# A change to a kernel

A Trainium2 kernel in Tile. Each change is traced through the code before it is run; then its result is given, and at the end why.

## The inputs

From the reference program:

~~~python
D_MODEL = 1024
BATCH = 1
SEQ = 512
DEPTH = 2
N_A_LAYERS = DEPTH // 2
N_B_LAYERS = DEPTH - N_A_LAYERS
EXPAND = 2
D_A = EXPAND * D_MODEL
POOL_WINDOWS = (2, 4, 8, 16)
N_POOL_GROUPS = len(POOL_WINDOWS)
POOL_GW = D_A // N_POOL_GROUPS
ATTN_PAIRS = ((128, 1), (512, 4), (2048, 16))
N_GROUPS = len(ATTN_PAIRS)
N_HEADS = 16
HEAD_DIM = D_MODEL // N_HEADS
D_B = N_HEADS * HEAD_DIM
BLK = 128
DN_ALPHA = (2 * DEPTH) ** 0.25
DN_BETA = (8 * DEPTH) ** -0.25
LN_EPS = 1e-5
NEG_INF = -1e30
DEPTH_2 = 1
MIX_W = 1024
CONV_K = 3
CONV_GROUPS = 8
HEAD_DIM_2 = 64
N_KV = 4
HPG = N_HEADS // N_KV
KV_W = N_KV * HEAD_DIM_2
L_CMP = 32
STRIDE_CMP = 16
CMP_HIDDEN = 128
L_SEL = 64
N_SEL_BLOCKS = 16
WINDOW = 512
Q_BLOCK = 16
CHUNK = 128
GM_GROUPS = 8
GM_GW = MIX_W // GM_GROUPS
N_BRANCH = 3
EPS = 1e-6
NEG = -1e30
A_OFF = 0
A_COLS = 4 * MIX_W
B_OFF = A_OFF + A_COLS
B_COLS = 2 * MIX_W + 6 * KV_W + 3 * N_HEADS
C_OFF = B_OFF + B_COLS
C_COLS = 3 * MIX_W
G_OFF = C_OFF + C_COLS
def setup_inputs(seed=0):
    out = dict(first_inputs(seed))
    for name, value in second_inputs(seed + 1).items():
        if name != "x":
            out[name + "_2"] = value
    for name, value in third_inputs(seed + 2).items():
        if name != "x":
            out[name + "_3"] = value
    return out
def setup_inputs(seed=0):
    import zlib
    import numpy as np
    out = dict(_drawn_inputs(seed))
    spreads = {}
    factors = {'norm2_w_3': 3.184}
    for name, (base, spread) in spreads.items():
        noise = np.random.default_rng([zlib.crc32(name.encode()), seed]).standard_normal(out[name].shape)
        drawn = base * np.exp(spread * noise) if base else spread * noise
        out[name] = __import__('jax').numpy.asarray(drawn.astype(out[name].dtype))
    for name, factor in factors.items():
        out[name] = (out[name] * factor).astype(out[name].dtype)
    return out
~~~

## The kernel

This version passes the check below. Parts that the changes do not touch are left out, as marked.

~~~python
import math
from contextlib import ExitStack
import numpy as np
import concourse.bass as bass
import concourse.tile as tile
from concourse import mybir
F32 = mybir.dt.float32
F32R = mybir.dt.float32r
I32 = mybir.dt.int32
U8 = mybir.dt.uint8
AF = mybir.ActivationFunctionType
ALU = mybir.AluOpType
AX = mybir.AxisListType
PSUM = bass.MemoryType.PSUM
P = 128
S = 512
D = 1024
NT = S // P
KT = D // P
ALPHA = 4.0 ** 0.25
LN_EPS = 1e-5
EPS = 1e-6
NEG = -1e30
POOL_W = (2, 4, 8, 16)
SLOPES_1 = [[2.0 ** (-8.0 * (g * 16 + h + 1) / 48) for h in range(16)] for g in range(3)]
# ... lines 26 to 34 left out
class K:
    def __init__(self, ctx, tc, I):
        self.tc, self.nc, self.I = tc, tc.nc, I
        self.tasks, self.cols = [], {}
        ep = ctx.enter_context
        self.const = ep(tc.tile_pool(name="const", bufs=1))
        self.wp = ep(tc.tile_pool(name="wp", bufs=3))
        self.big = ep(tc.tile_pool(name="big", bufs=6))
        self.wk = ep(tc.tile_pool(name="wk", bufs=2))
        self.sm = ep(tc.tile_pool(name="sm", bufs=3))
        self.mmp = ep(tc.tile_pool(name="mmp", bufs=3, space=PSUM))
        self.sp = ep(tc.tile_pool(name="sp", bufs=2, space=PSUM))
        self.tp = ep(tc.tile_pool(name="tp", bufs=2, space=PSUM))
        self.op = ep(tc.tile_pool(name="op", bufs=1, space=PSUM))
        self.dr = ep(tc.tile_pool(name="dr", bufs=1, space=bass.MemoryType.DRAM))
    def b16(self, dt=F32, shape=(P, KT, S), name="b"):
        return self.big.tile(list(shape), dt, name=name, tag="b16")
    def f(self, name, shape=(P, S), dt=F32):
        return self.wk.tile(list(shape), dt, name=name, tag="f", bufs=8)
    def qt(self, name, shape=(P, S), dt=F32):
        return self.wk.tile(list(shape), dt, name=name, tag="q", bufs=2)
    def a(self, name, shape=(P, S), dt=F32):
        return self.wk.tile(list(shape), dt, name=name, tag="a", bufs=6)
    def x4(self, name, shape=(P, D), dt=F32):
        return self.wk.tile(list(shape), dt, name=name, tag="x4", bufs=6)
    def small(self, shape, tag="sm", dt=F32, bufs=None):
        return self.sm.tile(list(shape), dt, name=tag, tag=tag, bufs=bufs)
    def mm(self, shape=(P, S), name="mm"):
        return self.mmp.tile(list(shape), F32, name=name, tag="mm")
    def ps_s(self, shape=(P, S)):
        return self.sp.tile(list(shape), F32, name="S", tag="S")
    def ps_t(self, shape=(P, NT, P)):
        return self.tp.tile(list(shape), F32, name="T", tag="T")
    def ps_o(self, shape=(P, S)):
        return self.op.tile(list(shape), F32, name="O", tag="O")
    def col(self, name, shape):
        t = self.const.tile(list(shape), F32, name=name)
# ... lines 72 to 78 stand in the diff
        t = self.x4("row", (P, n))
        self.nc.sync.dma_start(out=t, in_=bass.AP(tensor=ap.tensor, offset=ap.offset, ap=[[0, P], [1, n]]))
        return t
    def wraw(self, src, kt, n):
        r = self.wp.tile([P, kt, n], F32, name="wr", tag="wr", bufs=3)
        self.nc.sync.dma_start(out=r, in_=src)
        return r
    def w(self, src, kt, n=P):
        with self.tc.high_priority():
            r = self.wraw(src, kt, n)
            h = self.wp.tile([P, kt, n], F32R, name="wh", tag="wh")
            l = self.wp.tile([P, kt, n], F32R, name="wl", tag="wl")
            self.nc.scalar.activation(h, r, AF.Copy)
            self.nc.vector.tensor_sub(l, r, h.bitcast(F32))
        return h, l
    def split(self, hi, lo, src):
        self.nc.scalar.activation(hi, src, AF.Copy)
        self.nc.vector.tensor_sub(lo, src, hi.bitcast(F32))
    def prod_a(self, ps, w, x, kt, first=True, last=True, tok=slice(0, S), k0=0):
        mm = self.nc.tensor.matmul
        (wh, wl), (xh, xl) = w, x
        for k in range(kt):
            mm(ps, lhsT=wh[:, k], rhs=xh[:, k0 + k, tok], start=first and k == 0, stop=False)
            mm(ps, lhsT=wh[:, k], rhs=xl[:, k0 + k, tok], start=False, stop=False)
            mm(ps, lhsT=wl[:, k], rhs=xh[:, k0 + k, tok], start=False, stop=last and k == kt - 1)
    def form_a(self, src, x, kt=KT, tok=slice(0, S), n=P):
        w = self.w(src, kt, n)
        ps = self.mm((n, tok.stop - tok.start))
        self.prod_a(ps, w, x, kt, tok=tok)
        return ps
    def prod_b(self, ps, ws, x, sel, kts, k0=0, first=True, last=True):
# ... lines 110 to 127 left out
    def form_b(self, src, x, evac, sels, kts=(4, 4), k0w=0, k0x=0, pair=True):
        ws = self.w_b(src, k0w, kts)
        n = len(sels)
        i = 0
        while i < n:
            c = 2 if pair and i + 1 < n else 1
            ps = self.mm((P, c, 256))
            for j in range(c):
                self.prod_b(ps[:, j], ws, x, sels[i + j], kts, k0=k0x)
            evac(i, c, ps)
            i += c
    def rsqrt(self, v, n, mult, eps):
        nc = self.nc
        x = self.small((P, n), "rs_x")
        nc.vector.tensor_scalar(x, v, mult, eps, op0=ALU.mult, op1=ALU.add)
        y = self.small((P, n), "rs_y")
        s = self.small((P, n), "rs_s", I32)
        nc.vector.tensor_scalar(s, x.bitcast(I32), 1, None, op0=ALU.logical_shift_right)
        nc.vector.tensor_scalar(y.bitcast(I32), s, -1.0, float(0x5F3759DF), op0=ALU.mult, op1=ALU.add)
        a = self.small((P, n), "rs_a")
        for _ in range(3):
            nc.vector.tensor_mul(a, y, y)
            nc.vector.tensor_mul(a, a, x)
            nc.vector.tensor_scalar(a, a, -0.5, 1.5, op0=ALU.mult, op1=ALU.add)
            nc.vector.tensor_mul(y, y, a)
        return y
    def mean_rstd(self, halves, eps):
# ... lines 155 to 158 left out
        mv = self.small((P, 2), "mv")
        nc.vector.bn_aggr(mv, st)
        return mv[:, 0:1], self.rsqrt(mv[:, 1:2], 1, 1.0, eps)
    def bcast_tok(self, src, n=NT):
# ... lines 163 to 166 left out
    def ln_stats(self, st, j, y):
        t = self.ps_t()
        for n in range(NT):
            self.nc.tensor.transpose(t[:, n], y[:, n * P:(n + 1) * P], self.ident)
        for n in range(NT):
            self.nc.vector.bn_stats(st[:, n, j], t[:, n])
    def ln_end(self, st, eps):
        mv = self.small((P, NT, 2), "mv4", bufs=1)
        for n in range(NT):
            self.nc.vector.bn_aggr(mv[:, n], st[:, n])
        m = self.bcast_tok(mv[:, :, 0])
        return m, self.bcast_tok(self.rsqrt(mv[:, :, 1], NT, 1.0, eps))
    def rms_add(self, ps, j, x, kt=KT):
# ... lines 180 to 182 left out
        self.nc.tensor.matmul(ps, lhsT=self.ones, rhs=sq, start=j == 0, stop=j == kt - 1)
    def rms_end(self, ps, n=NT):
# ... lines 185 to 190 left out
    def modulate(self, j, x, r, A, B, dst):
        t = self.f("md")
        self.nc.vector.tensor_mul(t, x, r)
        self.nc.scalar.activation(t, t, AF.Identity, scale=A[:, j:j + 1], bias=B[:, j:j + 1])
        self.split(dst[0][:, j], dst[1][:, j], t)
# ... lines 196 to 226 left out
    def bg(self, n):
        for _ in range(n):
            if self.tasks:
                self.tasks.pop(0)()
# ... lines 231 to 235 left out
        self.ident = self.col("ident", (P, P))
# ... lines 237 to 242 left out
def block1(k, xT):
    nc, I = k.nc, k.I
    acc = k.b16(name="xT")
# ... lines 246 to 255 left out
    for half in range(2):
        z = None
        for g in (2 * half, 2 * half + 1):
# ... lines 259 to 280 left out
            for m in range(4):
                ps = k.form_a(I["w_in_a"][16 + 4 * g + m], x)
                sg = k.f("sg")
                nc.scalar.activation(sg, ps, AF.Silu)
                ps = k.form_a(I["w_grp_a"][g, m], (pg[:, 0], pg[:, 1]), kt=4)
                t = k.f("zt")
                nc.vector.scalar_tensor_tensor(t, ps, scale_a[:, 4 * g + m:4 * g + m + 1], sg, op0=ALU.mult, op1=ALU.mult)
                kk = 4 * (g % 2) + m
                k.split(z[0][:, kk], z[1][:, kk], t)
                k.bg(1)
        for j in range(8):
            ps = k.form_a(I["w_out_a"][j, :, 8 * half:8 * half + 8], z)
            a = acc[:, j]
            if half == 0:
                nc.vector.scalar_tensor_tensor(a, a, ALPHA, ps, op0=ALU.mult, op1=ALU.add)
            else:
                nc.vector.tensor_add(a, a, ps)
                k.ln_stats(st, j, a)
            k.bg(1)
    h1 = k.b16(F32R, name="h1h"), k.b16(F32R, name="h1l")
    mean, rstd = k.ln_end(st, LN_EPS)
    for j in range(8):
        a = acc[:, j]
        ln_apply(k, 0, j, a, mean, rstd)
        k.split(h1[0][:, j], h1[1][:, j], a)
    return acc, h1
def ln_apply(k, l, j, a, mean, rstd):
    nc = k.nc
    nc.vector.tensor_sub(a, a, mean)
    nc.vector.tensor_mul(a, a, rstd)
    nc.scalar.activation(a, a, AF.Identity, scale=k.vec("ln_g", l)[:, j:j + 1], bias=k.vec("ln_b", l)[:, j:j + 1])
def block1b(k, acc, h1, x2d, A, B):
    nc, I = k.nc, k.I
    accd = k.dr.tile([P, KT, S], F32, name="accd")
    for q in range(2):
        nc.scalar.dma_start(out=accd[:, 4 * q:4 * q + 4], in_=acc[:, 4 * q:4 * q + 4])
    ctx = ctx_steps(k)
# ... lines 318 to 325 stand in the diff
    M, L = (mgt[:, 11], mgt[:, 12]), (mgt[:, 13], mgt[:, 14])
    nat = [lambda t, kk, n=n: t[:, kk, n * P:(n + 1) * P] for n in range(NT)]
    perm = [lambda t, kk, n=n: t[:, kk, n:S:NT] for n in range(NT)]
    V = [None] * 3
    for j in range(8):
        if j % 2 == 0:
            for g in range(3):
                V[g] = k.x4(f"v{g}", (P, NT, 256))
                k.form_b(I["w_v"][4 * g + j // 2], h1,
                         lambda i, c, ps, g=g: nc.scalar.activation(V[g][:, i:i + c], ps, AF.Copy),
                         nat if g == 0 else perm)
        q, kk = [None] * 3, [None] * 3
        for g in range(3):
            for nm, dst, src in (("q", q, I["w_in_b"]), ("k", kk, I["w_k"])):
                ps = k.form_a(src[8 * g + j], h1)
                t = k.f("qk")
                o, i_ = (t, ps) if g == 0 else (t.rearrange("p (r i) -> p r i", r=NT), ps.rearrange("p (i r) -> p r i", r=NT))
                if nm == "q":
                    nc.scalar.activation(o, i_, AF.Copy, scale=0.125)
# ... lines 345 to 361 stand in the diff
                    pe = k.a("pe", (P, 2, 256))
                    blocks = []
                    for a in range(2):
                        n = 2 * n2 + a
                        qa = (q[0] if g == 0 else q[1])[r, n * P:(n + 1) * P]
                        c0 = 0
# ... lines 368 to 380 stand in the diff
                    tps = k.ps_t()
                    for a, b in blocks:
                        nc.tensor.transpose(tps[:, 2 * a + b], pe[:, a, b * P:(b + 1) * P], k.ident)
                    pt = k.a("pt", (P, NT, P))
                    b0 = 2 * blocks[0][0] + blocks[0][1]
                    if n2:
                        nc.scalar.activation(pt[:, b0:], tps[:, b0:], AF.Copy)
                    else:
# ... lines 389 to 403 stand in the diff
    sgt = k.b16(name="sgt")
    for j in range(8):
        ps = k.form_a(I["w_in_b"][24 + j], h1)
        nc.scalar.activation(sgt[:, j], ps, AF.Silu)
    acc = k.b16(name="acc1")
    for q in range(2):
        nc.sync.dma_start(out=acc[:, 4 * q:4 * q + 4], in_=accd[:, 4 * q:4 * q + 4])
    stp = mgt[:, 0:2].rearrange("p a b c -> p (a b c)").rearrange("p (a b) -> p a b", a=NT)
    nc.vector.tensor_copy(stp[:, :, :16], M[1])
    nc.vector.tensor_copy(stp[:, :, 16:], L[1])
    def permute(src, n, to_nat, tag):
        tps = k.ps_t((n, NT, P))
        for r in range(NT):
            nc.tensor.transpose(tps[:, r], src[:, r], k.ident)
        row = k.f("prow", (n, S))
        if to_nat:
            nc.vector.tensor_copy(row.rearrange("p (i r) -> p r i", r=NT), tps)
        else:
            nc.vector.tensor_copy(row.rearrange("p (r i) -> p r i", r=NT), tps.rearrange("p a b -> p (a b)").rearrange("p (i r) -> p r i", r=NT))
        tp2 = k.ps_t((P, NT, n))
        for r in range(NT):
            nc.tensor.transpose(tp2[:, r], row[:, r * P:(r + 1) * P], k.ident[:n, :n])
# ... lines 426 to 450 left out
    mg = k.b16(F32R, name="mgh"), k.b16(F32R, name="mgl")
    for j in range(8):
        t0, t1 = k.ps_t(), k.ps_t()
        for n in range(NT):
            nc.tensor.transpose(t0[:, n], O0[:, n, 2 * j:2 * j + 2].rearrange("p a b -> p (a b)"), k.ident)
        c = k.f("mc")
        nc.scalar.activation(c, t0.rearrange("p a b -> p (a b)"), AF.Copy)
        for n in range(NT):
            nc.tensor.transpose(t1[:, n], O1[:, n, 2 * j:2 * j + 2].rearrange("p a b -> p (a b)"), k.ident)
# ... lines 460 to 462 left out
        k.split(mg[0][:, j], mg[1][:, j], c)
    st = k.small((P, NT, 8, 6), "bst", bufs=1)
    for j in range(8):
        ps = k.form_a(I["w_out_b"][j], mg)
        a = acc[:, j]
        nc.vector.scalar_tensor_tensor(a, a, ALPHA, ps, op0=ALU.mult, op1=ALU.add)
        k.ln_stats(st, j, a)
    mean, rstd = k.ln_end(st, LN_EPS)
    ss = k.mm((1, S))
    for j in range(8):
        ln_apply(k, 1, j, acc[:, j], mean, rstd)
        nc.sync.dma_start(out=x2d[:, j], in_=acc[:, j])
        k.rms_add(ss, j, acc[:, j])
    r = k.rms_end(ss)
    h = k.b16(F32R, name="h2h"), k.b16(F32R, name="h2l")
    for j in range(8):
        k.modulate(j, acc[:, j], r, A, B, h)
    return h
def branch(k, i, y, hT, mT, js=range(8)):
    nc, I = k.nc, k.I
    for j in js:
        th = k.f("th")
        nc.scalar.activation(th, k.form_a(I["w_g2"][8 * i + j], hT), AF.Tanh, scale=0.5)
        ps = k.form_a(I["w_br"][i, j], y)
        if i == 0:
            nc.vector.scalar_tensor_tensor(mT[:, j], th, 1.0, ps, op0=ALU.add, op1=ALU.mult)
        else:
            nc.vector.scalar_tensor_tensor(th, th, 1.0, ps, op0=ALU.add, op1=ALU.mult)
            nc.gpsimd.tensor_add(mT[:, j], mT[:, j], th)
def branch_a(k, hT):
    nc, I = k.nc, k.I
    cw, cb = k.col("conv_w", (P, 8, 3)), k.col("conv_b", (P, 8))
    y = k.b16(F32R, name="yAh"), k.b16(F32R, name="yAl")
    m = []
    yield y, m
    for j in range(8):
        cg = k.f("cg")
        nc.scalar.activation(cg, k.form_a(I["w_a2"][8 + j], hT), AF.Copy)
        u = k.f("cu", (P, S + 2))
        nc.gpsimd.memset(u[:, :2], 0.0)
        nc.vector.tensor_mul(u[:, 2:], cg, k.form_a(I["w_a2"][16 + j], hT))
        c = k.f("cc")
        nc.vector.tensor_scalar(c, u[:, :S], cw[:, j, 0:1], cb[:, j:j + 1], op0=ALU.mult, op1=ALU.add)
        nc.vector.scalar_tensor_tensor(c, u[:, 1:S + 1], cw[:, j, 1:2], c, op0=ALU.mult, op1=ALU.add)
        nc.vector.scalar_tensor_tensor(c, u[:, 2:], cw[:, j, 2:3], c, op0=ALU.mult, op1=ALU.add)
# ... lines 508 to 513 left out
    m.append(k.b16(name="mT"))
# ... lines 515 to 517 left out
def block2(k, hT, x2d, x3d):
    nc, I = k.nc, k.I
    nat = [lambda t, kk, n=n: t[:, kk, n * P:(n + 1) * P] for n in range(NT)]
# ... lines 521 to 524 left out
    kcmp = k.const.tile([P, 2, 2, 32], F32, name="kcmp")
    nc.gpsimd.memset(kcmp, 0.0)
    vbd = k.const.tile([64, 2, 2, 64], F32, name="vbd")
    nc.gpsimd.memset(vbd, 0.0)
    for nm in ("k", "v"):
        kg = k.b16(shape=(P, 16, 125), name="kg")
        nc.sync.dma_start(out=kg[:, :, 124], in_=I["pos_c" + nm])
        for tl in range(2):
            ps = k.form_a(I["w_c" + nm][tl], hT)
            for hf in range(2):
                hh = 2 * tl + hf
                v = ps[64 * hf:64 * hf + 64].rearrange("p (j m b) -> p b m j", m=8, b=2)
                for b in range(2):
                    for mh in range(2):
                        o = kg[64 * b:64 * b + 64, 8 * mh:8 * mh + 8, 31 * hh:31 * hh + 31]
                        i_ = v[:, b, :, mh:mh + 31]
                        if mh:
                            nc.vector.tensor_copy(o, i_)
                        else:
                            nc.scalar.activation(o, i_, AF.Copy)
        ph = k.mm((P, 125))
        for q in range(4):
            w1 = k.wraw(I[f"w_c{nm}1"][:, 4 * q:4 * q + 4], 4, P)
            for m in range(4):
                mm_i = 4 * q + m
# ... lines 550 to 560 stand in the diff
            pk = pk.rearrange("p (a b j) -> p a b j", a=2, b=2)
            for par in range(2):
# ... lines 563 to 569 stand in the diff
                nc.tensor.matmul(pv, lhsT=hs[:, 2 * kp:2 * kp + 2].rearrange("p a b -> p (a b)"), rhs=w2, start=True, stop=True)
                for i in range(2):
                    nc.vector.tensor_copy(vbd[32 * i:32 * i + 32, kp, i], pv[32 * i:32 * i + 32])
    KK, VV = [], []
    for b in range(2):
        t = k.x4("ks", (P, 2, S))
        for tl in range(2):
            nc.scalar.activation(t[:, tl], k.form_a(I["w_ks"][2 * b + tl], hT), AF.Copy)
        KK.append(t)
    for b in range(2):
        t = k.x4("vs", (P, NT, 256))
        k.form_b(I["w_vs"][b], hT, lambda i, c, ps, t=t: nc.vector.tensor_copy(t[:, i:i + c], ps), nat)
        VV.append(t)
    ps = k.form_a(I["w_gl"], hT, n=48)
    gt = k.f("gt", (48, S))
    nc.scalar.activation(gt, ps, AF.Copy)
# ... lines 586 to 592 stand in the diff
    ON = k.b16(shape=(P, NT, 16, 64), name="ON")
    fill = branch_a(k, hT)
    yA, mA = next(fill)
    for kp in range(2):
        for i in range(4):
            q = k.qt("q")
            nc.scalar.activation(q, k.form_a(I["w_q2"][4 * kp + i], hT), AF.Copy, scale=0.125)
            hs = slice(8 * kp + i, 8 * kp + i + 5, 4)
            sps = k.ps_s((P, NT, 2, 32))
            for n in range(NT):
                nc.tensor.matmul(sps[:, n].rearrange("p a b -> p (a b)"), lhsT=q[:, n * P:(n + 1) * P],
                                 rhs=kcmp[:, kp].rearrange("p a b -> p (a b)"), start=True, stop=True)
            sb = k.a("sb", (P, NT, 2, 32))
            for par in range(2):
                nc.vector.scalar_tensor_tensor(sb[:, :, par], RC, SLOPES_2[8 * kp + 4 * par + i], sps[:, :, par], op0=ALU.mult, op1=ALU.add)
            m = k.small((P, NT, 2), "cm")
            nc.vector.tensor_reduce(m, sb, axis=AX.X, op=ALU.max)
            nc.vector.tensor_sub(sb, sb, m[:, :, :, None].to_broadcast([P, NT, 2, 32]))
            pe = k.a("pe", (P, NT, 2, 32))
            nc.scalar.activation(pe, sb, AF.Exp)
            l = k.small((P, NT, 2), "cl")
            nc.vector.tensor_reduce(l, pe, axis=AX.X, op=ALU.add)
            nc.vector.reciprocal(l, l)
            nc.vector.tensor_mul(l, l, gN[:, :, hs, 0])
            nc.vector.tensor_scalar(l[:, 0], l[:, 0], vc0, None, op0=ALU.mult)
            tps = k.ps_t((64, NT, P))
            for n in range(NT):
                nc.tensor.transpose(tps[:, n], pe[:, n].rearrange("p a b -> p (a b)"), k.ident)
            pt = k.a("pt", (64, NT, P))
            nc.scalar.activation(pt, tps, AF.Copy)
            po = k.ps_o((P, NT, 2, 64))
# ... lines 624 to 626 left out
            for par in range(2):
# ... lines 628 to 630 left out
                B = k.f("B")
                nc.gpsimd.tensor_scalar(B, RS, SLOPES_2[h], 0.0, op0=ALU.mult, op1=ALU.add)
                po = k.ps_o((P, NT, 2, 64))
                lt = k.small((P, NT, 2), "lt")
                for n in range(NT):
                    W = (n + 1) * P
                    for b in range(2):
                        sps = k.ps_s((P, W))
                        nc.tensor.matmul(sps, lhsT=q[rr, n * P:(n + 1) * P], rhs=KK[b][rr, kp, :W], start=True, stop=True)
                        sb = k.a("sb", (P, W))
# ... lines 641 to 645 left out
                        tps = k.ps_t((P, n + 1, P))
                        for c in range(n + 1):
                            nc.tensor.transpose(tps[:, c], pe[:, c * P:(c + 1) * P], k.ident)
                        pt = k.a("pt", (P, n + 1, P))
# ... lines 650 to 667 left out
    for j in range(8):
        z = k.f("cz")
        nc.scalar.activation(z, k.form_a(I["w_z2"][j], hT), AF.Silu)
        tps = k.ps_t()
# ... lines 672 to 683 left out
    def evac(i, c, ps, cc):
        nc.scalar.activation(vN[:, i:i + c, cc * 256:(cc + 1) * 256], ps, AF.Gelu_apprx_tanh)
        if cc == 3:
            for n in range(i, i + c):
                a = vN[:, n]
                mean, rstd = k.mean_rstd([a[:, :512], a[:, 512:]], EPS)
# ... lines 690 to 692 left out
    for cc in range(4):
        k.form_b(I["w_v2"][cc], hT, lambda i, c, ps, cc=cc: evac(i, c, ps, cc), nat)
    y = k.b16(F32R, name="yCh"), k.b16(F32R, name="yCl")
    for j in range(8):
# ... lines 697 to 700 left out
        sps = k.ps_s((P, NT, P))
# ... lines 702 to 709 left out
    mo = k.b16(F32R, name="moh"), k.b16(F32R, name="mol")
    for j in range(8):
        nc.scalar.activation(mo[0][:, j], mT[:, j], AF.Copy, scale=0.5)
        nc.vector.scalar_tensor_tensor(mo[1][:, j], mT[:, j], 0.5, mo[0][:, j].bitcast(F32), op0=ALU.mult, op1=ALU.subtract)
    res = k.b16(name="x2r")
    for q in range(4):
        nc.sync.dma_start(out=res[:, 2 * q:2 * q + 2], in_=x2d[:, 2 * q:2 * q + 2])
    acc = k.b16(name="acc2")
    ss = k.ps_o((1, S))
    for j in range(8):
        ps = k.form_a(I["w_out2"][j], mo)
        nc.scalar.activation(acc[:, j], ps, AF.Copy)
        k.rms_add(ss, j, acc[:, j])
    r = k.rms_end(ss)
    ss = k.ps_o((1, S))
    g = k.cols["G2"]
    for j in range(8):
        a = acc[:, j]
        nc.vector.tensor_mul(a, a, r)
        nc.vector.scalar_tensor_tensor(a, a, g[:, j:j + 1], res[:, j], op0=ALU.mult, op1=ALU.add)
        nc.sync.dma_start(out=x3d[:, j], in_=a)
        k.rms_add(ss, j, a)
    r = k.rms_end(ss)
    h = k.b16(F32R, name="h3h"), k.b16(F32R, name="h3l")
# ... lines 734 to 749 stand in the diff
    k.ctxd = k.dr.tile([P, 8, 2, P], F32, name="ctxd")
    A, B = k.cols["Ac"], k.cols["Bc"]
    hc = k.b16(F32R, shape=(P, 2, KT, CT), name="hc")
    x = (hc[:, 0], hc[:, 1])
    ss = k.mm((1, CT))
    for q in range(4):
        t = k.f("ctx", (P, 2, CT))
        nc.sync.dma_start(out=t, in_=I["ctx"][:, 2 * q:2 * q + 2])
# ... lines 758 to 760 left out
    for q in range(4):
        t = k.f("ctx", (P, 2, CT))
        nc.sync.dma_start(out=t, in_=I["ctx"][:, 2 * q:2 * q + 2])
        nc.vector.tensor_mul(t, t, r[:, None, :].to_broadcast([P, 2, CT]))
        for j in range(2):
            c = 2 * q + j
            nc.scalar.activation(t[:, j], t[:, j], AF.Identity, scale=A[:, c:c + 1], bias=B[:, c:c + 1])
        k.split(x[0][:, 2 * q:2 * q + 2], x[1][:, 2 * q:2 * q + 2], t)
    yield
    vc = k.b16(shape=(P, 2, D), name="vc")
    sels = [lambda t, kk, n=n: t[:, kk, n * P:(n + 1) * P] for n in range(2)]
    for cc in range(4):
        k.form_b(I["w_i3"][cc], x, lambda i, c, ps, cc=cc: nc.scalar.activation(vc[:, i:i + c, cc * 256:(cc + 1) * 256], ps, AF.Copy), sels)
        yield
    for h in range(8):
# ... lines 776 to 791 stand in the diff
                nc.tensor.transpose(tps[:, 2 * d + c], kk[:, d, c * P:(c + 1) * P], k.ident)
        kn = nl.rearrange("p d (c i) -> p (d c) i", i=P)
        nc.vector.tensor_copy(kn, tps)
        po = k.ps_o((P, 2, P))
        for d in range(2):
            for c in range(2):
                nc.tensor.matmul(po[:, d], lhsT=kn[:, 2 * d + c], rhs=vc[:, c, h * P:(h + 1) * P], start=c == 0, stop=c == 1)
        st = kk[:, 0].rearrange("p (d i) -> p d i", i=P)
        nc.scalar.activation(st, po, AF.Copy)
        nc.sync.dma_start(out=k.ctxd[:, h], in_=st)
# ... lines 802 to 870 stand in the diff
    nc.sync.dma_start(out=SS[:, 1, NT - 1], in_=k.ctxd[:, h, 1])
    for d in range(2):
# ... lines 873 to 879 stand in the diff
        for c in cs:
            nc.tensor.matmul(ps[:, c], lhsT=kn[:, c], rhs=V[:, c, hv], start=True, stop=True)
        for c in cs:
            o = c + 1 if d == 0 else c - 1
            nc.vector.scalar_tensor_tensor(SS[:, d, o], SS[:, d, c], dec[:, d, c:c + 1], ps[:, c], op0=ALU.mult, op1=ALU.add)
    po = k.ps_o((P, NT, P))
    for c in range(NT):
        cs = slice(c * P, (c + 1) * P)
        nc.tensor.matmul(po[:, c], lhsT=A[:, c], rhs=V[:, c, hv], start=True, stop=False)
        nc.tensor.matmul(po[:, c], lhsT=QI[:, 0, cs], rhs=SS[:, 0, c], start=False, stop=False)
        nc.tensor.matmul(po[:, c], lhsT=QI[:, 1, cs], rhs=SS[:, 1, c], start=False, stop=True)
    ss = k.small((P, NT), "ss4")
    o = k.f("o3", (P, NT, P))
    for c in range(NT):
        nc.scalar.activation(o[:, c], po[:, c], AF.Square, accum_out=ss[:, c:c + 1])
    r = k.rsqrt(ss, NT, 1.0 / P, EPS)
    nc.vector.tensor_mul(o, po, r[:, :, None].to_broadcast([P, NT, P]))
    sg = k.f("sg3")
    nc.scalar.activation(sg, k.form_a(I["w_gg3"][h], hT), AF.Silu)
    tps = k.ps_t()
    for c in range(NT):
        nc.tensor.transpose(tps[:, c], o[:, c], k.ident)
    nc.vector.scalar_tensor_tensor(sg, tps.rearrange("p a b -> p (a b)"), gnw, sg, op0=ALU.mult, op1=ALU.mult)
    k.split(y[0][:, h], y[1][:, h], sg)
def block3(k, hT, x3d, out):
    nc, I = k.nc, k.I
    nat = [lambda t, kk, n=n: t[:, kk, n * P:(n + 1) * P] for n in range(NT)]
    rst = k.wk.tile([P, S], F32, name="rst", tag="cR", bufs=1)
    nc.sync.dma_start(out=rst, in_=I["rst"])
    masks = k.const.tile([P, len(LEVELS) + 2, P], U8, name="masks")
    mf = k.x4("mf", (P, len(LEVELS) + 2, P))
    nc.sync.dma_start(out=mf, in_=I["masks"])
    nc.vector.tensor_copy(masks, mf)
    gnw = k.col("gnw", (P, 1))
# ... lines 914 to 974 stand in the diff
        nc.scalar.activation(mo[0][:, j], yT[:, j], AF.Copy, scale=0.5)
        nc.vector.scalar_tensor_tensor(mo[1][:, j], yT[:, j], 0.5, mo[0][:, j].bitcast(F32), op0=ALU.mult, op1=ALU.subtract)
    res = k.b16(name="x3r")
    for q in range(4):
        nc.sync.dma_start(out=res[:, 2 * q:2 * q + 2], in_=x3d[:, 2 * q:2 * q + 2])
    ss = k.ps_o((1, S))
    g = k.cols["gt1"]
    for j in range(8):
        ps = k.form_a(I["w_out3"][j], mo)
        nc.vector.scalar_tensor_tensor(res[:, j], ps, g[:, j:j + 1], res[:, j], op0=ALU.mult, op1=ALU.add)
        k.rms_add(ss, j, res[:, j])
    r = k.rms_end(ss)
    h2 = k.b16(F32R, name="h4h"), k.b16(F32R, name="h4l")
    for j in range(8):
        k.modulate(j, res[:, j], r, k.cols["A4"], k.cols["B4"], h2)
    fw, fb = k.colb("fdw", (P, NF, 9)), k.col("fdb", (P, NF))
    g, fin = k.cols["gt2"], k.vec("final_w")
    acc = k.b16(name="acc3")
    ss = k.ps_o((1, S))
    for c0 in range(0, NF, 4):
        nk = min(4, NF - c0)
        ft = k.b16(F32R, shape=(P, 2, 4, S), name="ft")
        for jj in range(nk):
            j = c0 + jj
# ... lines 999 to 1010 left out
        for j in range(8):
# ... lines 1012 to 1017 left out
            if c0 + nk == NF:
                nc.vector.scalar_tensor_tensor(a, a, g[:, j:j + 1], res[:, j], op0=ALU.mult, op1=ALU.add)
                k.rms_add(ss, j, a)
    r = k.rms_end(ss)
    for j in range(8):
        a = acc[:, j]
        nc.vector.scalar_tensor_tensor(a, a, fin[:, j:j + 1], r, op0=ALU.mult, op1=ALU.mult)
        nc.sync.dma_start(out=out[:, j], in_=a)
def body(tc, I, out):
    nc = tc.nc
    with ExitStack() as ctx:
        k = K(ctx, tc, I)
        k.setup()
        x2d = k.dr.tile([P, KT, S], F32, name="x2d")
        x3d = k.dr.tile([P, KT, S], F32, name="x3d")
        c2, c3, cc3 = (k.sc[:, i] for i in range(3))
        for n, i, c, g in (("Bc", 0, cc3, None), ("Ac", 1, cc3, ("norm1_w",))):
            k.add_vec(n, "w_mod", "b_mod", i, c, g, g is not None)
        k.add_vec("B2", "w_ada", "b_ada", 0, c2)
        k.add_vec("A2", "w_ada", "b_ada", 1, c2, ("g_pre",), True)
        k.add_vec("G2", "w_ada", "b_ada", 2, c2, ("g_post",))
        k.add_vec("B3", "w_mod", "b_mod", 0, c3)
        k.add_vec("A3", "w_mod", "b_mod", 1, c3, ("norm1_w",), True)
        k.add_vec("gt1", "w_mod", "b_mod", 2, c3)
        k.add_vec("B4", "w_mod", "b_mod", 3, c3)
        k.add_vec("A4", "w_mod", "b_mod", 4, c3, ("norm2_w",), True)
        k.add_vec("gt2", "w_mod", "b_mod", 5, c3)
        acc, h1 = block1(k, I["xT"])
        h2 = block1b(k, acc, h1, x2d, k.cols["A2"], k.cols["B2"])
        h3 = block2(k, h2, x2d, x3d)
        block3(k, h3, x3d, out)
def pack_a(w):
    k, n = w.shape
    return w.reshape(k // P, P, n // P, P).transpose(2, 1, 0, 3)
def pack_b(w):
    k, n = w.shape
    return w.reshape(k // P, P, n // 256, 256).transpose(2, 1, 0, 3)
def pack_c(w):
    k, n = w.shape
    return w.reshape(k // P, P, n // S, S).transpose(2, 1, 0, 3)
def cols(v):
    return v.reshape(-1, P).T
def constants():
    f = np.float32
    p = np.arange(P)[:, None]
    out = {"ident": np.eye(P, dtype=f), "invcnt": np.repeat((1.0 / np.arange(1, 17, dtype=f))[None], P, 0)}
# ... lines 1064 to 1152 left out
    I = {n[3:]: nc.dram_tensor(n, v.shape, mybir.dt.from_np(v.dtype), kind="ExternalInput").ap() for n, v in arrays.items()}
# ... lines 1154 to 1158 left out
~~~

## The check

Each version is built for the chip and then run in the instruction-level simulator with its race detector on. The run must end, and the outputs must be finite and agree with the reference within bounds. A version can fail by a data race, a semaphore race, a deadlock, NaN or inf, wrong values, a read of memory that it has not written, or a refusal by the build. The simulator fills memory that was never written with NaN and refuses most reads of bytes that still belong to an earlier tile. Tile gives a tile its slot at its first write; tiles of one tag take their slots in the order in which the code first writes them, while other ready work may be reordered; a deadlock over slots is found when the kernel is built.

## Change 1, to the kernel above

~~~diff
--- before.py
+++ after.py
@@ -72,7 +72,7 @@
         self.nc.sync.dma_start(out=t, in_=self.I[name])
         return t
     def colb(self, name, shape):
-        t = self.wk.tile(list(shape), F32, name=name, tag="B", bufs=5)
+        t = self.wk.tile(list(shape), F32, name=name, tag="B", bufs=4)
         self.nc.sync.dma_start(out=t, in_=self.I[name])
         return t
     def row(self, ap, n=D):
@@ -318,8 +318,6 @@
     next(ctx)
     R = k.wk.tile([P, 4, P], F32, name="R", tag="cR", bufs=1)
     nc.sync.dma_start(out=R, in_=I["R"])
-    R0 = R[:, 0:2].rearrange("p a b -> p (a b)")
-    R12 = R[:, 2:4]
     O0 = k.b16(shape=(P, NT, 16, 64), name="O0")
     O1 = k.b16(shape=(P, NT, 16, 64), name="O1")
     mgt = k.x4("mgt", (P, 16, NT, 16))
@@ -345,17 +343,16 @@
                 else:
                     nc.vector.tensor_copy(o, i_)
                 dst[g] = t
-        for hh in range(2):
-            h = 2 * j + hh
-            r = slice(64 * hh, 64 * hh + 64)
-            B0 = k.wk.tile([P, 256], F32, name="B", tag="B", bufs=5)
-            nc.gpsimd.tensor_scalar(B0, R0, SLOPES_1[0][h], None, op0=ALU.mult)
-            B1 = k.wk.tile([P, 2, P], F32, name="B", tag="B", bufs=5)
-            for i in range(2):
-                nc.gpsimd.tensor_scalar(B1[:, i], R12[:, i], SLOPES_1[1 + i][h], None, op0=ALU.mult)
+        for g in range(2):
             po = k.ps_o((P, 2, NT, 64))
-            hv = (h % 4) * 64
-            for g in range(2):
+            for hh in range(2):
+                h = 2 * j + hh
+                r = slice(64 * hh, 64 * hh + 64)
+                hv = (h % 4) * 64
+                B = k.wk.tile([P, 2, P], F32, name="B", tag="B", bufs=4)
+                for i in range(2):
+                    nc.gpsimd.tensor_scalar(B[:, i], R[:, 2 * g + i], SLOPES_1[g + (i if g else 0)][h], 0.0, op0=ALU.mult, op1=ALU.add)
+                B = B.rearrange("p a b -> p (a b)")
                 for n2 in range(2):
                     sps = k.ps_s((P, 2, 256))
                     sb = k.a("sb", (P, 2, 256))
@@ -368,13 +365,11 @@
                         if g == 0:
                             c0 = P if n == 0 else 0
                             nc.tensor.matmul(sps[:, a, c0:], lhsT=qa, rhs=kk[0][r, (n - 1) * P + c0:(n + 1) * P], start=True, stop=True)
-                            Bt = B0
                         else:
                             nc.tensor.matmul(sps[:, a, :P], lhsT=qa, rhs=kk[1][r, n * P:(n + 1) * P], start=True, stop=True)
                             nc.tensor.matmul(sps[:, a, P:], lhsT=q[2][r, n * P:(n + 1) * P], rhs=kk[2][r, n * P:(n + 1) * P], start=True, stop=True)
-                            Bt = B1.rearrange("p a b -> p (a b)")
                         m = M[g][:, n, h:h + 1]
-                        nc.vector.tensor_tensor_reduce(out=sb[:, a, c0:], in0=sps[:, a, c0:], in1=Bt[:, c0:], scale=-1.0, scalar=3e38,
+                        nc.vector.tensor_tensor_reduce(out=sb[:, a, c0:], in0=sps[:, a, c0:], in1=B[:, c0:], scale=-1.0, scalar=3e38,
                                                        op0=ALU.add, op1=ALU.min, accum_out=m)
                         nc.scalar.activation(pe[:, a, c0:], sb[:, a, c0:], AF.Exp, bias=m, scale=-1.0, accum_out=L[g][:, n, h:h + 1])
                         blocks += [(a, b) for b in range(c0 // P, 2)]
@@ -389,15 +384,15 @@
                         nc.vector.tensor_copy(pt[:, b0:], tps[:, b0:])
                     for a, b in blocks:
                         n = 2 * n2 + a
-                        if g == 0:
-                            rhs = V[0][:, n - 1 + b, hv:hv + 64]
-                        else:
-                            rhs = V[1 + b][:, n, hv:hv + 64]
+                        rhs = (V[0][:, n - 1 + b, hv:hv + 64] if g == 0 else V[1 + b][:, n, hv:hv + 64])
                         first = b == 0 or (g == 0 and n == 0)
-                        nc.tensor.matmul(po[:, g, n], lhsT=pt[:, 2 * a + b], rhs=rhs, start=first, stop=b == 1)
-            nc.vector.tensor_copy(O0[:, :, h], po[:, 0])
-            nc.scalar.activation(O1[:, :, h], po[:, 1], AF.Copy)
-            k.bg(4)
+                        nc.tensor.matmul(po[:, hh, n], lhsT=pt[:, 2 * a + b], rhs=rhs, start=first, stop=b == 1)
+                k.bg(2)
+            o = (O0, O1)[g][:, :, 2 * j:2 * j + 2].rearrange("p n h d -> p h n d")
+            if g == 0:
+                nc.vector.tensor_copy(o, po)
+            else:
+                nc.scalar.activation(o, po, AF.Copy)
             next(ctx, None)
     for _ in ctx:
         pass
@@ -550,11 +545,11 @@
                 nc.tensor.matmul(ph, lhsT=w1[:, m], rhs=kg[:, mm_i], start=mm_i == 0, stop=mm_i == 15)
         pb = k.small((P, 1), "pb", bufs=2)
         nc.vector.tensor_copy(pb, ph[:, 124:125])
-        hs = k.wk.tile([P, 4, 32], F32, name="hs", tag="B", bufs=5)
+        hs = k.wk.tile([P, 4, 32], F32, name="hs", tag="B", bufs=4)
         nc.vector.memset(hs, 0.0)
         nc.scalar.activation(hs[:, :, :31], ph[:, :124].rearrange("p (h j) -> p h j", h=4), AF.Silu, bias=pb)
         if nm == "k":
-            w2 = k.wk.tile([P, P], F32, name="w2", tag="B", bufs=5)
+            w2 = k.wk.tile([P, P], F32, name="w2", tag="B", bufs=4)
             nc.sync.dma_start(out=w2, in_=I["w_ck2"])
             pk = k.mm((P, P))
             nc.tensor.matmul(pk, lhsT=w2, rhs=hs.rearrange("p a b -> p (a b)"), start=True, stop=True)
@@ -563,7 +558,7 @@
                 rr = slice(64 * par, 64 * par + 64)
                 nc.vector.tensor_copy(kcmp[rr, :, par], pk[rr, :, par])
         else:
-            w2 = k.wk.tile([P, 64], F32, name="w2", tag="B", bufs=5)
+            w2 = k.wk.tile([P, 64], F32, name="w2", tag="B", bufs=4)
             nc.sync.dma_start(out=w2, in_=I["w_cv2"])
             for kp in range(2):
                 pv = k.mm((64, 64))
@@ -586,7 +581,7 @@
     tps = k.ps_t((P, NT, 48))
     for n in range(NT):
         nc.tensor.transpose(tps[:, n], gt[:, n * P:(n + 1) * P], k.ident[:48, :48])
-    gN = k.wk.tile([P, NT, 16, 3], F32, name="gN", tag="B", bufs=5)
+    gN = k.wk.tile([P, NT, 16, 3], F32, name="gN", tag="B", bufs=4)
     gv = gN.rearrange("p n h b -> p n (h b)")
     nc.scalar.activation(gv, tps, AF.Tanh, scale=0.5)
     nc.vector.tensor_scalar(gv, gv, 0.5, 0.5, op0=ALU.mult, op1=ALU.add)
@@ -734,16 +729,14 @@
     for j in range(8):
         k.modulate(j, acc[:, j], r, k.cols["A3"], k.cols["B3"], h)
     return h
-def decay(k, ps2, kk, sp):
+def decay(k, ps2, t, sp, tp=None):
     nc = k.nc
     for d in range(2):
-        nc.vector.tensor_scalar(kk[:, d], ps2[d], -40.0, None, op0=ALU.max)
-    nc.scalar.activation(sp, kk, AF.Exp, scale=-1.0)
+        nc.vector.tensor_scalar(t[:, d], ps2[d], -40.0, None, op0=ALU.max)
+    nc.scalar.activation(sp, t, AF.Exp, scale=-1.0)
     nc.scalar.activation(sp, sp, AF.Ln, bias=1.0)
-    nc.gpsimd.tensor_add(kk, kk, sp)
-    nc.scalar.activation(kk, kk, AF.Exp, scale=-1.0)
+    nc.vector.tensor_add(t, t, sp)
     nc.vector.tensor_scalar(sp, sp, LOG_G_MIN, None, op0=ALU.min)
-    return kk, sp
 def ctx_steps(k):
     nc, I = k.nc, k.I
     CT = 256
@@ -776,16 +769,17 @@
         pf = k.form_a(I["w_f3"][h], x, tok=slice(0, CT))
         pb = k.form_a(I["w_f3"][8 + h], x, tok=slice(0, CT))
         w = k.x4("cx", (P, 4, CT))
-        kk, nl = decay(k, (pf, pb), w[:, :2], w[:, 2:])
+        kk, nl = w[:, :2], w[:, 2:]
+        decay(k, (pf, pb), kk, nl)
         one = k.ones.to_broadcast([P, CT])
         for d in range(2):
             nc.vector.tensor_tensor_scan(nl[:, d], one, nl[:, d], 0.0, op0=ALU.mult, op1=ALU.add)
         e = k.small((P, 1), "pe_c")
         nc.vector.tensor_scalar(e, nl[:, 0, CT - 1:CT], -1.0, None, op0=ALU.mult)
-        nc.scalar.activation(nl[:, 0], nl[:, 0], AF.Exp, bias=e)
-        nc.scalar.activation(nl[:, 1], nl[:, 1], AF.Exp, scale=-1.0)
-        nc.vector.tensor_mul(kk[:, 0], kk[:, 0], nl[:, 0])
-        nc.vector.tensor_mul(kk[:, 1, 1:], kk[:, 1, 1:], nl[:, 1, :CT - 1])
+        nc.vector.tensor_sub(kk[:, 0], nl[:, 0], kk[:, 0])
+        nc.vector.tensor_add(kk[:, 1, 1:], nl[:, 1, :CT - 1], kk[:, 1, 1:])
+        nc.scalar.activation(kk[:, 0], kk[:, 0], AF.Exp, bias=e)
+        nc.scalar.activation(kk[:, 1], kk[:, 1], AF.Exp, scale=-1.0)
         tps = k.ps_t()
         for d in range(2):
             for c in range(2):
@@ -802,69 +796,66 @@
         yield
 LEVELS = (128, 64, 32, 16, 8)
 DIAG = 4
-def gla_head(k, h, hT, V, rst, masks, gnw, DB, y):
+def gla_head(k, h, hT, V, R, rst, masks, gnw, DB, y):
     nc, I = k.nc, k.I
     pf = k.form_a(I["w_f3"][h], hT)
     pb = k.form_a(I["w_f3"][8 + h], hT)
-    kk, nl = decay(k, (pf, pb), k.x4("kk", (P, 2, S)), k.x4("sp", (P, 2, S)))
+    t, nl = k.x4("kk", (P, 2, S)), k.x4("sp", (P, 2, S))
+    decay(k, (pf, pb), t, nl)
     q = k.f("q3")
     nc.scalar.activation(q, k.form_a(I["w_q3"][h], hT), AF.Copy)
-    pp = k.x4("pp", (P, 2, S))
+    pp = R[:, 1::2]
     nc.vector.tensor_tensor_scan(pp[:, 0], rst, nl[:, 0], 0.0, op0=ALU.mult, op1=ALU.add)
     nc.vector.memset(pp[:, 1, 0:1], 0.0)
     nc.vector.tensor_tensor_scan(pp[:, 1, 1:], nl[:, 1, :S - 1], rst[:, 1:], 0.0, op0=ALU.add, op1=ALU.mult)
+    nc.vector.tensor_sub(R[:, 0], R[:, 1], t[:, 0])
+    nc.vector.tensor_add(R[:, 2], R[:, 3], t[:, 1])
     dd = k.x4("dd", (P, 2, S))
     b8 = lambda t: t.rearrange("p (b l) -> p b l", l=DIAG)
     pm = [b8(pp[:, d])[:, :, DIAG // 2:DIAG // 2 + 1].to_broadcast([P, S // DIAG, DIAG]) for d in range(2)]
     nc.vector.tensor_sub(b8(dd[:, 0]), b8(pp[:, 0]), pm[0])
-    nc.gpsimd.tensor_sub(b8(dd[:, 1]), pm[1], b8(pp[:, 1]))
-    QD, KD = k.x4("QD", (P, 2, S)), k.x4("KD", (P, 2, S))
+    nc.vector.tensor_sub(b8(dd[:, 1]), pm[1], b8(pp[:, 1]))
+    QD = k.x4("QD", (P, 2, S))
     nc.scalar.activation(QD, dd, AF.Exp, scale=-1.0)
-    nc.scalar.activation(KD, dd, AF.Exp)
     nc.vector.tensor_mul(QD, QD, q[:, None, :].to_broadcast([P, 2, S]))
-    nc.gpsimd.tensor_mul(KD, KD, kk)
+    nc.vector.tensor_sub(dd, dd, t)
+    nc.scalar.activation(dd, dd, AF.Exp)
     for d in range(2):
         ps = k.ps_s((P, NT, P))
         for c in range(NT):
-            nc.tensor.matmul(ps[:, c], lhsT=KD[:, d, c * P:(c + 1) * P], rhs=QD[:, d, c * P:(c + 1) * P], start=True, stop=True)
+            nc.tensor.matmul(ps[:, c], lhsT=dd[:, d, c * P:(c + 1) * P], rhs=QD[:, d, c * P:(c + 1) * P], start=True, stop=True)
         nc.vector.copy_predicated(DB[:, d], masks[:, len(LEVELS) + d:len(LEVELS) + d + 1, :].to_broadcast([P, NT, P]), ps)
     A = k.f("A", (P, NT, P))
     nc.vector.tensor_add(A, DB[:, 0], DB[:, 1])
     for li, L in enumerate(LEVELS):
         hl, nb = L // 2, S // L
         E = k.x4("E", (P, 2, S))
-        ev = E.rearrange("p d (b l) -> p (d b) l", l=L)
-        pv = pp.rearrange("p d (b l) -> p (d b) l", l=L)
-        pm = pv[:, :, hl:hl + 1].to_broadcast([P, 2 * nb, hl])
-        nc.vector.tensor_sub(ev[:, :, :hl], pm, pv[:, :, :hl])
-        nc.gpsimd.tensor_sub(ev[:, :, hl:], pv[:, :, hl:], pm)
+        rv, ev = (t.rearrange("p d (b l) -> p d b l", l=L) for t in (R, E))
+        mid = lambda a: a[:, :, :, hl:hl + 1].to_broadcast([P, 2, nb, hl])
+        nc.vector.tensor_sub(ev[:, :, :, :hl], mid(rv[:, 1::2]), rv[:, 0::3, :, :hl])
+        for d in range(2):
+            nc.vector.tensor_sub(ev[:, d, :, hl:], rv[:, 2 - d, :, hl:], rv[:, 3 - 2 * d, :, hl:hl + 1].to_broadcast([P, nb, hl]))
         nc.scalar.activation(E, E, AF.Exp, scale=-1.0)
-        KS, QM = k.a("KS"), k.a("QM")
-        b3 = lambda t: t.rearrange("p (b l) -> p b l", l=L)
-        nc.gpsimd.tensor_mul(b3(KS)[:, :, :hl], b3(kk[:, 0])[:, :, :hl], ev[:, :nb, :hl])
-        nc.vector.tensor_mul(b3(KS)[:, :, hl:], b3(kk[:, 1])[:, :, hl:], ev[:, nb:, hl:])
-        nc.gpsimd.tensor_mul(b3(QM)[:, :, :hl], b3(q)[:, :, :hl], ev[:, nb:, :hl])
-        nc.vector.tensor_mul(b3(QM)[:, :, hl:], b3(q)[:, :, hl:], ev[:, :nb, hl:])
+        nc.vector.tensor_mul(E[:, 1], E[:, 1], q)
         ps = k.ps_s((P, NT, P))
         for c in range(NT):
-            nc.tensor.matmul(ps[:, c], lhsT=KS[:, c * P:(c + 1) * P], rhs=QM[:, c * P:(c + 1) * P], start=True, stop=True)
+            nc.tensor.matmul(ps[:, c], lhsT=E[:, 0, c * P:(c + 1) * P], rhs=E[:, 1, c * P:(c + 1) * P], start=True, stop=True)
         nc.vector.copy_predicated(A, masks[:, li:li + 1, :].to_broadcast([P, NT, P]), ps)
     tot = k.small((P, 2, NT), "tot")
     c4 = lambda t: t.rearrange("p (c i) -> p c i", i=P)
-    nc.vector.tensor_copy(tot[:, 0], c4(pp[:, 0])[:, :, P - 1])
-    nc.vector.tensor_add(tot[:, 1], c4(pp[:, 1])[:, :, P - 1], c4(nl[:, 1])[:, :, P - 1])
-    dd = k.x4("dd", (P, 2, S))
-    for d in range(2):
-        nc.vector.tensor_sub(c4(dd[:, d]), tot[:, d, :, None].to_broadcast([P, NT, P]), c4(pp[:, d]))
+    nc.vector.tensor_scalar(tot[:, 0], c4(pp[:, 0])[:, :, P - 1], -1.0, None, op0=ALU.mult)
+    nc.vector.scalar_tensor_tensor(tot[:, 1], c4(pp[:, 1])[:, :, P - 1], -1.0, c4(nl[:, 1])[:, :, P - 1], op0=ALU.mult, op1=ALU.subtract)
     dec = k.small((P, 2, NT), "dec")
-    nc.scalar.activation(dec, tot, AF.Exp, scale=-1.0)
-    QI = k.x4("QI", (P, 2, S))
+    nc.scalar.activation(dec, tot, AF.Exp)
+    QI, KI = k.x4("QI", (P, 2, S)), k.x4("KI", (P, 2, S))
     nc.scalar.activation(QI[:, 0], pp[:, 0], AF.Exp, scale=-1.0)
-    nc.scalar.activation(QI[:, 1], dd[:, 1], AF.Exp, scale=-1.0)
-    nc.scalar.activation(dd[:, 0], dd[:, 0], AF.Exp, scale=-1.0)
-    nc.scalar.activation(dd[:, 1], pp[:, 1], AF.Exp, scale=-1.0)
-    nc.gpsimd.tensor_mul(QI, QI, q[:, None, :].to_broadcast([P, 2, S]))
-    nc.vector.tensor_mul(dd, dd, kk)
+    for c in range(NT):
+        cs = slice(c * P, (c + 1) * P)
+        nc.scalar.activation(QI[:, 1, cs], pp[:, 1, cs], AF.Exp, bias=tot[:, 1, c:c + 1])
+        if c < NT - 1:
+            nc.scalar.activation(KI[:, 0, cs], R[:, 0, cs], AF.Exp, bias=tot[:, 0, c:c + 1])
+    nc.scalar.activation(KI[:, 1, P:], R[:, 2, P:], AF.Exp, scale=-1.0)
+    nc.vector.tensor_mul(QI, QI, q[:, None, :].to_broadcast([P, 2, S]))
     SS = k.x4("SS", (P, 2, NT, P))
     hv = slice(h * P, (h + 1) * P)
     nc.sync.dma_start(out=SS[:, 0, 0], in_=k.ctxd[:, h, 0])
@@ -873,7 +864,7 @@
         tps = k.ps_t()
         cs = (0, 1, 2) if d == 0 else (3, 2, 1)
         for c in cs:
-            nc.tensor.transpose(tps[:, c], dd[:, d, c * P:(c + 1) * P], k.ident)
+            nc.tensor.transpose(tps[:, c], KI[:, d, c * P:(c + 1) * P], k.ident)
         kn = k.f("kn", (P, NT, P))
         nc.scalar.activation(kn[:, min(cs):max(cs) + 1], tps[:, min(cs):max(cs) + 1], AF.Copy)
         ps = k.ps_s((P, NT, P))
@@ -914,61 +905,47 @@
     dww, dwb = k.colb("dww", (P, 8, 31)), k.col("dwb", (P, 8))
     clw, clb = k.col("clw", (P, 8)), k.col("clb", (P, 8))
     nc.vector.tensor_scalar(dww, dww, 0.5, None, op0=ALU.mult)
-    cy = k.b16(name="cy")
-    bst = k.wk.tile([P, NT, 8, 6], F32, name="bst", tag="B", bufs=5)
-    for j in range(8):
+    V = k.b16(shape=(P, NT, D), name="V3")
+    for cc in range(4):
+        k.form_b(I["w_i3"][cc], hT, lambda i, c, ps, cc=cc: nc.scalar.activation(V[:, i:i + c, cc * 256:(cc + 1) * 256], ps, AF.Copy), nat)
+    cyd = k.dr.tile([P, KT, S], F32, name="cyd")
+    bst = k.small((P, NT, 8, 6), "bst", bufs=1)
+    DB = k.const.tile([P, 2, NT, P], F32, name="DB")
+    nc.gpsimd.memset(DB, 0.0)
+    R = k.b16(shape=(P, 2, 4, S), name="R3")
+    y = k.b16(F32R, name="yhgh"), k.b16(F32R, name="yhgl")
+    for j in range(8):
+        gla_head(k, j, hT, V, R[:, j % 2], rst, masks, gnw, DB, y)
         th = k.f("th")
         nc.scalar.activation(th, k.form_a(I["w_cvb"][j], hT), AF.Tanh, scale=0.5)
         u = k.f("uc", (P, S + 30))
         nc.gpsimd.memset(u[:, :15], 0.0)
         nc.gpsimd.memset(u[:, S + 15:], 0.0)
         nc.vector.scalar_tensor_tensor(u[:, 15:S + 15], th, 1.0, k.form_a(I["w_cva"][j], hT), op0=ALU.add, op1=ALU.mult)
-        c = cy[:, j]
+        c = k.f("cy")
         nc.vector.tensor_scalar(c, u[:, :S], dww[:, j, 0:1], dwb[:, j:j + 1], op0=ALU.mult, op1=ALU.add)
         for t in range(1, 31):
             nc.vector.scalar_tensor_tensor(c, u[:, t:t + S], dww[:, j, t:t + 1], c, op0=ALU.mult, op1=ALU.add)
-        tps = k.ps_t()
-        for n in range(NT):
-            nc.tensor.transpose(tps[:, n], c[:, n * P:(n + 1) * P], k.ident)
-        for n in range(NT):
-            nc.vector.bn_stats(bst[:, n, j], tps[:, n])
-    V = k.b16(shape=(P, NT, D), name="V3")
-    for cc in range(4):
-        k.form_b(I["w_i3"][cc], hT, lambda i, c, ps, cc=cc: nc.scalar.activation(V[:, i:i + c, cc * 256:(cc + 1) * 256], ps, AF.Copy), nat)
-    mv = k.small((P, NT, 2), "mv4", bufs=1)
-    for n in range(NT):
-        nc.vector.bn_aggr(mv[:, n], bst[:, n])
-    rs = k.rsqrt(mv[:, :, 1], NT, 1.0, EPS)
-    bc = []
-    for src in (mv[:, :, 0], rs):
-        tps = k.ps_t()
-        for n in range(NT):
-            nc.tensor.transpose(tps[:, n], src[:, n:n + 1].to_broadcast([P, P]), k.ident)
-        t = k.f("bcs")
-        nc.scalar.activation(t, tps.rearrange("p a b -> p (a b)"), AF.Copy)
-        bc.append(t)
+        k.ln_stats(bst, j, c)
+        nc.sync.dma_start(out=cyd[:, j], in_=c)
+    yT = k.b16(name="yT")
+    for j in range(8):
+        th = k.f("th")
+        nc.scalar.activation(th, k.form_a(I["w_ghg"][j], hT), AF.Tanh, scale=0.5)
+        nc.vector.scalar_tensor_tensor(yT[:, j], th, 1.0, k.form_a(I["w_hg_out"][j], y), op0=ALU.add, op1=ALU.mult)
+    mean, rstd = k.ln_end(bst, EPS)
     y = k.b16(F32R, name="ycvh"), k.b16(F32R, name="ycvl")
     for j in range(8):
-        c = cy[:, j]
-        nc.vector.tensor_sub(c, c, bc[0])
-        nc.gpsimd.tensor_mul(c, c, bc[1])
-        t = k.f("cs")
-        nc.scalar.activation(t, c, AF.Silu, scale=clw[:, j:j + 1], bias=clb[:, j:j + 1])
-        k.split(y[0][:, j], y[1][:, j], t)
-    yT = k.b16(name="yT")
+        c = k.f("cy")
+        nc.sync.dma_start(out=c, in_=cyd[:, j])
+        nc.vector.tensor_sub(c, c, mean)
+        nc.vector.tensor_mul(c, c, rstd)
+        nc.scalar.activation(c, c, AF.Silu, scale=clw[:, j:j + 1], bias=clb[:, j:j + 1])
+        k.split(y[0][:, j], y[1][:, j], c)
     for j in range(8):
         th = k.f("th")
         nc.scalar.activation(th, k.form_a(I["w_gcv"][j], hT), AF.Tanh, scale=0.5)
-        nc.vector.scalar_tensor_tensor(yT[:, j], th, 1.0, k.form_a(I["w_cv_out"][j], y), op0=ALU.add, op1=ALU.mult)
-    DB = k.const.tile([P, 2, NT, P], F32, name="DB")
-    nc.gpsimd.memset(DB, 0.0)
-    y = k.b16(F32R, name="yhgh"), k.b16(F32R, name="yhgl")
-    for h in range(8):
-        gla_head(k, h, hT, V, rst, masks, gnw, DB, y)
-    for j in range(8):
-        th = k.f("th")
-        nc.scalar.activation(th, k.form_a(I["w_ghg"][j], hT), AF.Tanh, scale=0.5)
-        nc.vector.scalar_tensor_tensor(th, th, 1.0, k.form_a(I["w_hg_out"][j], y), op0=ALU.add, op1=ALU.mult)
+        nc.vector.scalar_tensor_tensor(th, th, 1.0, k.form_a(I["w_cv_out"][j], y), op0=ALU.add, op1=ALU.mult)
         nc.gpsimd.tensor_add(yT[:, j], yT[:, j], th)
     mo = k.b16(F32R, name="y3h"), k.b16(F32R, name="y3l")
     for j in range(8):
~~~

### Trace

1. The hunks, in order.
- `colb`, `hs`, `w2`, `gN`: tag "B" drops from 5 slots to 4.
- `block1b`: `R0` and `R12` removed. The loops become g outer, hh inner, with one `B` per (g, hh). `po` is indexed by hh and evacuated through a rearranged `O0`/`O1` view. `next(ctx)` and `k.bg` move.
- `decay` leaves `t` = max(x,-40) + softplus(-x), without the exp.
- `ctx_steps` adds the logarithms before the exp.
- `gla_head`: `pp` lives in `R[:, 1::2]`, new `R[:,0]` and `R[:,2]`, new levels, negated `tot`, new x4 tile `KI`.
- `block3`: conv interleaved with `gla_head`, DRAM tile `cyd`, b16 tile `R3`, `bst` in pool `sm`, `ln_end` reused, branch order swapped.

2. `B` values. For g=0, `R[:, i]` with `SLOPES_1[0]`, i=0,1, equals the old `B0`. For g=1, `R[:, 2+i]` with `SLOPES_1[1+i]` equals the old `B1`. GpSimd touches SBUF only. `M[g][:, n, h]` indexing is unchanged.

3. `po` is 2×4×64×4 = 2048 bytes, one bank. For hh=0, n=0, g=0 there is one matmul with `first` true. For n=1, b=0 starts and b=1 stops. Each group ends before the next start, and the Trainium skill, "PSUM — Partial Sum Buffer", says a start clears bits and not data, so finished columns survive. The view `p n h d -> p h n d` is [P,2,4,64], matching `po[:, hh, n]`.

4. Do tiles held across `next(ctx)` now block? `q` and `kk` (6 tiles of tag "f", 8 slots) and three `V` (x4) stay live after g=0, exactly as they stayed live after hh=0 before; `next(ctx)` still runs 16 times. `V`×3 + `mgt` = 4 of 6 slots, and `cx` takes a fifth. `ctx_steps` allocates `ps_o` (1 slot) after the copy out of `po` is written, so that slot frees.

5. Tag "B" with 4 slots. In `block2`: `hs`, `w2`, `hs`, `w2`, `gN`; the fifth needs the first `hs`, whose last reader is the `pk` matmul, which does not need `gN`. In `block3` `bst` has left the tag, leaving `dww` and later `fw` and `fb`. No cycle forms. The new `bst` repeats the shape, tag and `bufs=1` of `st` in `block1b`, whose last reader is `ln_end` there.

6. `ctx_steps`. Old forward: exp(-t)·exp(cum - total). New: exp((cum - t) + e), with e = -total. Old backward: exp(-t)·exp(-cum[i-1]). New: exp(-(cum[i-1] + t)), column 0 being exp(-t). Both agree, and both exponents are ≤ 0.

7. Writes to `R` (shape [P,4,S] per head). `R[:,1]` is the forward scan. `R[:,3]` gets column 0 by memset and columns 1.. by the scan. Then `R[:,0]` = pf - t0 and `R[:,2]` = pb + t1. All four rows are written before any read, in half `j % 2`.

8. Diagonal part. `QD` = exp(-dd)·q is formed first, then `dd` = exp(dd - t), which is the old `KD` = exp(dd)·exp(-t). Since t ≥ 0 the exponent only shrinks.

9. Levels, with mf and mb the midpoints at index hl.
- `rv[:, 0::3]` selects rows 0 and 3; `rv[:, 1::2]` selects rows 1 and 3.
- First half, E0: mf - (pf - t0), so exp gives exp(-t0)·exp(-(mf - pf)), the old `KS` first half.
- First half, E1: mb - pb; times q it is the old `QM` first half.
- Second half, d=0: row 2 minus the midpoint of row 3 = pb + t1 - mb, the old `KS` second half.
- Second half, d=1: row 1 minus the midpoint of row 1 = pf - mf, the old `QM` second half.
All of `E` is written, and every exponent is ≤ 0. For L=8, hl=4, nb=64: the operand is [P,2,64,4], with steps of 1536 and 1024 elements, inside 16 bits. All inputs start at partition 0.

10. Inter-chunk part. `tot` is now negative, so `dec` = exp(tot) matches. `QI[:,1]` = exp(pb - total) matches the old exp(-(total - pb)). `KI[:,0]` = exp(pf - t0 - total) and `KI[:,1]` = exp(-(pb + t1)) match. Is unwritten `KI` read? `KI[:,0]` is written for c=0,1,2 and read for `cs = (0, 1, 2)`. `KI[:, 1, P:]` covers chunks 1 to 3 and is read for `(3, 2, 1)`. No instruction reads the whole tile.

11. x4 slots (6) in one head, by first write: `t`, `nl`, `dd`, `QD`, five `E`, `QI`, `KI`, `SS`. `t` ends at `tensor_sub(dd, dd, t)`; `nl` lives until `tot`; `dd` and `QD` end at the diagonal matmuls; each `E` ends at its own matmuls. At the tail `QI`, `KI`, `SS` are live, and the next head's `t`, `nl`, `dd` fill six. Its `QD` waits for `KI` or `QI`, whose readers depend only on their own head.

12. b16 slots (6) in `block3`. In the loop: `hT`×2, `V3`, `R3`, `y`×2 = 6; the earlier `acc2` and `x2r` end at `modulate` and at the residual add. `yT` needs a seventh: `V3` and `R3` end with head 7, which needs no `yT`. Then `hT`×2, `y`×2, `yT` = 5. `ycvh` takes the sixth; `ycvl` waits for a `yhg` slot, freed by the `w_hg_out` matmuls, which depend on nothing later. `mo`×2 take the other `yhg` slot and one of `hT`; `x3r` follows.

13. Tag "f" in the loop: `q`, `A`, `kn`×2, `o`, `sg`, `th`, `u`, `c`, nine per trip against 8 slots. `c` needs one release, and `q` ends at the `QI` multiply. `u` is (512+30)×4 = 2168 bytes as before.

14. `mean` and `rstd` come from `bcast_tok`, and they are read across eight trips. The body of `bcast_tok` is left out, so its memory is not shown. In the printed loop only `k.f("cy")` is allocated, and `tensor_sub(c, c, mean)` has one other input, `c`, in SBUF, legal for either memory. If the two tiles hold `ps_t` slots, no `ps_t` is requested until the loop ends. If they hold "f" slots, six remain, and each `c` ends at its `split`. The Tanh activations that read the later `w_gcv` products in `mm` wait on `th` slots that those splits free.

15. `cyd[:, j]` is written by one DMA and read by another. The Trainium skill, "DMA: Bandwidth & Descriptors", warns that one queue does not order them. `cyd` is a tile of `k.dr`, so Tile tracks the write and the read and places the wait. Each j is written before it is read. `ln_stats(bst, j, c)` is the removed transpose and `bn_stats` block; `ln_end(bst, EPS)` uses the same eps.

16. `yT` is first written by the hg branch for all j, then the conv branch adds to it; the sum is the same. `DB` is zeroed once before head 0. SBUF shrinks by one "B" slot.

17. Weighing. The arithmetic matches term by term, the slot counts close with b16 at exactly six, and no read precedes its write. The riskiest new access is the read of the partly written `KI`, closed by `cs = (0, 1, 2) if d == 0 else (3, 2, 1)`. Residual doubt lies in the tight b16 count and the unseen `bcast_tok`. The forecast is a pass.

Verdict before the run: it passes the check (chance of passing: 80 in 100).

### Result

The version produced NaN or inf.

~~~text
NonfiniteError: S_10001 has 15872 nonfinite elements, 96.875%
~~~

## Trying a fix

The message counts 15872 nonfinite elements in tile `S_10001`, 96.875%, so 16384 in all. That fits `sps[:, :, par]` in `block2`: 128 × 4 × 32, with 31 of 32 columns bad and the zero column of `kcmp` sound. Both `q` and `kcmp` come from `hT`, whose last producer is `block1b`. There `B` is a parameter, the bias column `B2`. The change's lines `B = k.wk.tile(...)` and `B = B.rearrange(...)` rebind it, so `k.modulate(j, acc[:, j], r, A, B, h)` adds columns of the last slope-scaled distance tile. `R` is filled in a part left out; it likely holds masks near `NEG`, whose products overflow. No step of the trace notices the shared name. The repair keeps the parameter, so the tile gets its own name, `Bt`. `B` in `block2` shadows no parameter.

~~~diff
--- before.py
+++ after.py
@@ -350,8 +350,8 @@
                 r = slice(64 * hh, 64 * hh + 64)
                 hv = (h % 4) * 64
-                B = k.wk.tile([P, 2, P], F32, name="B", tag="B", bufs=4)
+                Bt = k.wk.tile([P, 2, P], F32, name="B", tag="B", bufs=4)
                 for i in range(2):
-                    nc.gpsimd.tensor_scalar(B[:, i], R[:, 2 * g + i], SLOPES_1[g + (i if g else 0)][h], 0.0, op0=ALU.mult, op1=ALU.add)
-                B = B.rearrange("p a b -> p (a b)")
+                    nc.gpsimd.tensor_scalar(Bt[:, i], R[:, 2 * g + i], SLOPES_1[g + (i if g else 0)][h], 0.0, op0=ALU.mult, op1=ALU.add)
+                Bt = Bt.rearrange("p a b -> p (a b)")
                 for n2 in range(2):
                     sps = k.ps_s((P, 2, 256))
@@ -370,5 +370,5 @@
                             nc.tensor.matmul(sps[:, a, P:], lhsT=q[2][r, n * P:(n + 1) * P], rhs=kk[2][r, n * P:(n + 1) * P], start=True, stop=True)
                         m = M[g][:, n, h:h + 1]
-                        nc.vector.tensor_tensor_reduce(out=sb[:, a, c0:], in0=sps[:, a, c0:], in1=B[:, c0:], scale=-1.0, scalar=3e38,
+                        nc.vector.tensor_tensor_reduce(out=sb[:, a, c0:], in0=sps[:, a, c0:], in1=Bt[:, c0:], scale=-1.0, scalar=3e38,
                                                        op0=ALU.add, op1=ALU.min, accum_out=m)
                         nc.scalar.activation(pe[:, a, c0:], sb[:, a, c0:], AF.Exp, bias=m, scale=-1.0, accum_out=L[g][:, n, h:h + 1])
~~~

With the tile named `Bt`, `modulate` again receives the `B2` column, so `hT` and the scores in `block2` return to ordinary size. No shape, tag or slot count moves, and the last "B" tile is no longer held until `modulate`. The build had already accepted the slots. What remains is a second fault in the rewritten `block3`, which the first fault kept out of sight; its arithmetic agrees term by term, so the risk is moderate. Chance of passing: 88 in 100.

The patched version passed the check.

The run confirms the cause: with the tile named `Bt`, `modulate` reads the `B2` column again and every output agrees, though the patched version was not run on a chip. The patch cures the fault, adds no order and gives up nothing of the change. What `R` holds stays a guess at left-out lines, which the pass does not settle. The lines that the change adds rebind no second parameter. `block1b` also rebinds `acc`, but on purpose, in a line that the change leaves alone.

## Why change 1 failed

The rule is Python name binding: an assignment to a parameter's name replaces it for the rest of the function, past the end of the loop that made it. The passing kernel was protected by the names `B0` and `B1`. The tile left over is that of g=1, h=15, so the bias became columns 0 to 7 of `R[:, 2]` times `SLOPES_1[1][15]`, about 0.025. A chip would read the same wrong bias (not run).

The trace in hindsight. Step 2 went wrong. It compared only the values: "For g=0, `R[:, i]` with `SLOPES_1[0]`, i=0,1, equals the old `B0`." It took `B` for a new local name and did not look for other uses of it in `block1b`. The signature and the closing `modulate` call were both printed, and no step visited that call.

Step 5 counted tag "B" only in `block2` and `block3`, so it missed that the last `B` of `block1b` lived until `modulate`; listing its readers would have exposed the fault. Step 17's "The arithmetic matches term by term" is therefore false for the bias of `h2`.

Steps 3, 12 and 13 hold on recount: 2048 bytes for `po`, six b16 tiles in the loop, nine "f" tiles per trip. So do the 16 calls of `next(ctx, None)` in step 4. That step overstated, without effect on the result, what stays live after g=0: `q[0]`, `kk[0]` and `V[0]` are read only when g is 0, so four of the six "f" tiles stay live there. `V` is made anew only at even j, so all three `V` stay live after g=0 of an even j, and two after g=0 of an odd j. Step 7 is loose too, also without effect: `R[:, 1]` is read to form `R[:, 0]`, and `R[:, 3]` to form `R[:, 2]`, so what holds is that each row is written before its own first read. The patched version passed with the rest of the change as it stood.

To carry over. When a change renames or merges local tiles inside a long function, check each new name against the function's parameters and against every later use of that name up to the `return`.
